# A change to a kernel

A Trainium2 kernel in Tile. Each change is traced through the code before it is run; then its result is given, and at the end why.

## The inputs

From the reference program:

~~~python
D_MODEL = 1024
BATCH = 1
SEQ = 512
DEPTH = 1
CHUNK = 64
CONV_CH = D_MODEL
CONV_K = 31
D_INNER = 2 * D_MODEL
HEAD_DIM = 64
N_HEADS = D_INNER // HEAD_DIM
N_GROUPS = 8
HEADS_PER_GROUP = N_HEADS // N_GROUPS
D_STATE = 128
SSM_CONV_K = 4
XBC_CH = D_INNER + 2 * N_GROUPS * D_STATE
FFN_HIDDEN = ((8 * D_MODEL // 3 + 255) // 256) * 256
RMS_EPS = 1e-6
LN_EPS = 1e-5
OFF_Z = 2 * CONV_CH
OFF_XBC = OFF_Z + D_INNER
OFF_DT = OFF_XBC + XBC_CH
OFF_GATE = OFF_DT + N_HEADS
IN_COLS = OFF_GATE + 2 * D_MODEL
kernel_name = "hybrid_conformer_ssd_block"
_drawn_inputs = setup_inputs
def setup_inputs(seed: int = 0) -> dict:
    key = jax.random.key(seed)
    ks = jax.random.split(key, 24)
    f32 = jnp.float32
    def nrm(k, shape, scale):
        return jax.random.normal(k, shape, f32) * scale
    def gain(k, n):
        return 1.0 + 0.05 * jax.random.normal(k, (DEPTH, n), f32)
    u = jax.random.uniform(ks[13], (DEPTH, N_HEADS), f32)
    dt0 = jnp.exp(u * (math.log(0.1) - math.log(1e-3)) + math.log(1e-3))
    dt_bias = dt0 + jnp.log(-jnp.expm1(-dt0))
    a_log = jnp.log(jax.random.uniform(ks[14], (DEPTH, N_HEADS), f32, 1.0, 16.0))
    return {
        "x": nrm(ks[0], (BATCH, SEQ, D_MODEL), 1.0),
        "mix_pre_g": gain(ks[1], D_MODEL),
        "w_in": nrm(ks[2], (DEPTH, D_MODEL, IN_COLS), D_MODEL ** -0.5),
        "gate_b": nrm(ks[3], (DEPTH, 2 * D_MODEL), 0.02),
        "glu_b": nrm(ks[4], (DEPTH, 2 * CONV_CH), 0.02),
        "conv_dw_w": nrm(ks[5], (DEPTH, CONV_K, CONV_CH), CONV_K ** -0.5),
        "conv_dw_b": nrm(ks[6], (DEPTH, CONV_CH), 0.02),
        "conv_ln_g": gain(ks[7], CONV_CH),
        "conv_ln_b": nrm(ks[8], (DEPTH, CONV_CH), 0.02),
        "conv_pw_w": nrm(ks[9], (DEPTH, CONV_CH, D_MODEL), CONV_CH ** -0.5),
        "conv_pw_b": nrm(ks[10], (DEPTH, D_MODEL), 0.02),
        "ssm_conv_w": nrm(ks[11], (DEPTH, SSM_CONV_K, XBC_CH), SSM_CONV_K ** -0.5),
        "ssm_conv_b": nrm(ks[12], (DEPTH, XBC_CH), 0.02),
        "dt_bias": dt_bias,
        "a_log": a_log,
        "d_skip": 1.0 + 0.1 * jax.random.normal(ks[15], (DEPTH, N_HEADS), f32),
        "ssm_norm_g": gain(ks[16], D_INNER),
        "ssm_out_w": nrm(ks[17], (DEPTH, D_INNER, D_MODEL), D_INNER ** -0.5),
        "w_out": nrm(ks[18], (DEPTH, D_MODEL, D_MODEL), D_MODEL ** -0.5),
        "mix_post_g": gain(ks[19], D_MODEL),
        "ffn_pre_g": gain(ks[20], D_MODEL),
        "w_gate_up": nrm(ks[21], (DEPTH, D_MODEL, 2 * FFN_HIDDEN), D_MODEL ** -0.5),
        "w_down": nrm(ks[22], (DEPTH, FFN_HIDDEN, D_MODEL), FFN_HIDDEN ** -0.5),
        "ffn_post_g": gain(ks[23], D_MODEL),
    }
def setup_inputs(seed=0):
    import zlib
    import numpy as np
    out = dict(_drawn_inputs(seed))
    spreads = {}
    factors = {'gate_b': 8.0,
     'glu_b': 5.604,
     'conv_dw_b': 3.211,
     'conv_ln_b': 6.83,
     'conv_pw_b': 4.181,
     'ssm_conv_b': 2.961}
    for name, (base, spread) in spreads.items():
        noise = np.random.default_rng([zlib.crc32(name.encode()), seed]).standard_normal(out[name].shape)
        drawn = base * np.exp(spread * noise) if base else spread * noise
        out[name] = jnp.asarray(drawn.astype(out[name].dtype))
    for name, factor in factors.items():
        out[name] = (out[name] * factor).astype(out[name].dtype)
    return out
~~~

## The kernel

This version passes the check below. Parts that the changes do not touch are left out, as marked.

~~~python
from contextlib import ExitStack
import numpy as np
import concourse.bass as bass
import concourse.tile as tile
from concourse import mybir
from concourse._compat import with_exitstack
from concourse.masks import make_identity, make_upper_triangular
F32 = mybir.dt.float32
F32R = mybir.dt.float32r
BF16 = mybir.dt.bfloat16
AF = mybir.ActivationFunctionType
ALU = mybir.AluOpType
PSUM = bass.MemoryType.PSUM
DRAM = bass.MemoryType.DRAM
P = 128
T = 512
NT = T // P
D = 1024
NK = D // P
DI = 2 * D
H = 32
HD = 64
G = 8
HG = H // G
GW = DI // G
KC = 31
KS = 4
FF = 2816
NF = FF // P
RMS_EPS = 1e-6
LN_EPS = 1e-5
OFF_Z = 2 * D
OFF_XBC = OFF_Z + DI
OFF_B = OFF_XBC + DI
OFF_C = OFF_B + G * P
OFF_DT = OFF_C + G * P
OFF_GATE = OFF_DT + H
PRM = [
# ... lines 39 to 51 left out
PRM_OFF = {}
# ... lines 53 to 56 left out
PRM_W = _o
FPG = PRM_OFF["ffn_pre_g"]
RAW_BUFS = 5
W_BUFS = 5
W_AHEAD = 3
NS = 9
EARLY = 3
DT2 = 5
VA_BUFS = 10
WARM = 10
RAW_AHEAD = 3
EARLY_U = 4
DMA_EVERY = 2
DMA_FROM = 8
NPAIR = 8
NCE = 3
NQ = NPAIR // 2
S_AHEAD = 4
R_AHEAD = 8
BLOCKS = ("s11", "s12", "s21", "s22")
TAPS_GLU = 12
TAPS = (6, 14, 18, 20, 20, 20, 20, 20)
TAPS_GATE = 10
ORDER = []
# ... lines 81 to 89 left out
ORDER += [("wo", _i) for _i in range(NK)]
ORDER += [("gu", 2 * _i) for _i in range(EARLY_U)] + [("gu", 2 * _i + 1) for _i in range(EARLY_U)]
ORDER += [("gu", _i) for _i in range(2 * EARLY_U, 2 * NF)]
ORDER += [("wd", _i) for _i in range(2 * NPAIR, NF)]
W_END = len(ORDER)
ORDER += [(_b, _j) for _b in BLOCKS for _j in range(NQ)]
def b3(ap, n):
    return ap.unsqueeze(len(ap.shape)).to_broadcast(list(ap.shape) + [n])
@with_exitstack
def block_kernel(ctx: ExitStack, tc: tile.TileContext, x, xT, prm, hp, gp, w, out):
    nc = tc.nc
    act, dve, pe, pool = nc.scalar, nc.vector, nc.tensor, nc.gpsimd
    cp = ctx.enter_context(tc.tile_pool(name="const", bufs=1))
    wp = ctx.enter_context(tc.tile_pool(name="wts", bufs=1))
    sm = ctx.enter_context(tc.tile_pool(name="small", bufs=1))
    place = ctx.enter_context(tc.tile_pool(name="place", bufs=1))
    place.tile([P, 40], F32, name="place")
    raws, split = {}, {}
    seq = {key: n for n, key in enumerate(ORDER)}
    def w_raw(n):
        if n < W_END and n not in raws:
            raws[n] = wp.tile([P, 1024], F32, tag="raw", bufs=RAW_BUFS, name=f"raw{n}")
            tc.keep_in_program_order(nc.sync.dma_start(raws[n], w[n]))
    def w_part(n, c):
        (hi, lo), src = split[n], raws[n]
        act.copy(hi[:, c], src[:, c])
        if n % DMA_EVERY == DMA_EVERY - 1 and DMA_FROM < n < seq[("gs", 0)]:
            act.activation(lo[:, c], hi[:, c].bitcast(F32), AF.Copy, scale=-1.0)
            pool.dma_start(lo[:, c], w[n][:, c].bitcast(F32R), accum_op=ALU.add)
        else:
            dve.tensor_tensor(out=lo[:, c], in0=src[:, c], in1=hi[:, c].bitcast(F32), op=ALU.subtract)
    def w_split(n, pool_=None, tags=None, bufs=2, parts=1):
        if n in split or n >= W_END:
            return
        for r in range(n, n + RAW_AHEAD):
            w_raw(r)
        tags, bufs = (tags, bufs) if tags else (("whi", "wlo"), W_BUFS)
        split[n] = [(pool_ or wp).tile([P, 1024], F32R, tag=tg, bufs=bufs, name=f"{tg}_{n}") for tg in tags]
        if parts == 1:
            w_part(n, slice(0, 1024))
    def w_get(*key):
        n = seq[key]
        for m in range(n, n + W_AHEAD + 1):
            w_split(m)
        return split[n]
    mark = {}
    def not_before(ins, first):
        edge = mybir.DependencyInfo(mybir.DependencyClass.NoSync, mybir.DependencyReason.DATA)
        tc.add_manual_dep(ins.ins, first.ins.name, edge, reason="spread")
    def mm3(ps, lh, ll, rh, rl, start, stop, more=False):
        mark["pe"] = pe.matmul(ps, lh, rh, start=start, stop=False, skip_group_check=more)
        pe.matmul(ps, lh, rl, start=False, stop=False, skip_group_check=more)
        pe.matmul(ps, ll, rh, start=False, stop=stop, skip_group_check=more)
    def power(out_, in_, mul, add, n):
        m = sm.tile([P, n], F32, tag=f"pm{n}", bufs=2, name="pm")
        pool.tensor_scalar(out=m, in0=in_, scalar1=mul, scalar2=add, op0=ALU.mult, op1=ALU.add)
        pool.tensor_tensor(out=out_, in0=m, in1=neg_half[:, :n], op=ALU.pow)
    ident = cp.tile([P, P], F32, name="ident")
    make_identity(nc, ident)
    neg_half = cp.tile([P, 4], F32, name="neg_half")
    pool.memset(neg_half, -0.5)
    prm_t = cp.tile([P, PRM_W], F32, name="prm_t")
    def col(name, i):
        o = PRM_OFF[name] + i
        return prm_t[:, o : o + 1]
    mid = ctx.enter_context(ExitStack())
    mix = ctx.enter_context(ExitStack())
    hp_pool = mix.enter_context(tc.tile_pool(name="hT", bufs=1, side="right"))
    hhi = hp_pool.tile([P, NK, T], F32R, tag="hi", name="hhi")
    hlo = hp_pool.tile([P, NK, T], F32R, tag="lo", name="hlo")
    hp_pool.tile([P, 16], F32, name="h_place")
    def proj(ps, wt, rhs=None):
        wh, wl = wt
        rhi, rlo = rhs or ([hhi[:, k, :] for k in range(NK)], [hlo[:, k, :] for k in range(NK)])
        for k in range(NK):
            c = slice(k * P, (k + 1) * P)
            mm3(ps, wh[:, c], wl[:, c], rhi[k], rlo[k], k == 0, k == NK - 1)
    sp = mid.enter_context(tc.tile_pool(name="mid", bufs=1))
    def va_tile(name):
        return sp.tile([P, T], F32, tag="va", bufs=VA_BUFS, name=name)
    def sg_tile(name):
        return sp.tile([P, T], F32, tag="sg", bufs=5, name=name)
    br = ctx.enter_context(ExitStack())
    ssd = br.enter_context(tc.tile_pool(name="ssd", bufs=1))
    dr = br.enter_context(tc.tile_pool(name="dr", bufs=1, space=DRAM))
    ps_ex = ctx.enter_context(ExitStack())
    ydp = ps_ex.enter_context(tc.tile_pool(name="ydp", bufs=1, space=PSUM))
    aux = ps_ex.enter_context(tc.tile_pool(name="aux", bufs=3, space=PSUM))
    mmp = ps_ex.enter_context(tc.tile_pool(name="mmp", bufs=3, space=PSUM))
    def mm_tile(name):
        return mmp.tile([P, T], F32, tag="mm", name=name)
    def aux_tile(name):
        return aux.tile([P, T], F32, tag="aux", name=name)
    def xbc_tile(name):
        return ssd.tile([P, T], F32, tag="xbc", bufs=7, name=name)
    def flat(a):
        return a.rearrange("p a b -> p (a b)")
    def in_order(ins):
        return tc.keep_in_program_order(ins)
    warm = cp.tile([P, 1], F32, name="warm")
    act.copy(warm, neg_half[:, :1])
    ps = aux_tile("warm_ps")
    for _ in range(WARM):
        in_order(pe.matmul(ps[:, :P], ident, ident, start=True, stop=True))
    in_order(nc.sync.dma_start(prm_t[:, :NK], prm[:, :NK]))
    xk = [(xbc_tile if k < 7 else va_tile)(f"xT{k}") for k in range(NK)]
    ehi = [sp.tile([P, T], F32R, tag=f"so{k}", name=f"ehi{k}") for k in range(NK)]
    eL = [ssd.tile([P, 4, T], F32R, tag="L", bufs=2, name=f"elo{k}") for k in range(2)]
    elo = [eL[k // 4][:, k % 4, :] for k in range(NK)]
    halves = [slice(0, 512), slice(512, 1024)]
    for n in range(2):
        raws[n] = wp.tile([P, 1024], F32, tag="raw", bufs=RAW_BUFS, name=f"raw{n}")
    def load(n, c):
        in_order(nc.sync.dma_start(raws[n][:, c], w[n][:, c]))
# ... lines 204 to 211 left out
    hp_t = ssd.tile([P, 3, H], F32, name="hp_t")
    in_order(nc.sync.dma_start(hp_t, hp))
    ones = ssd.tile([P, P], F32, name="ones")
    pool.memset(ones, 1.0)
    ssq = [ssd.tile([P, T], F32, tag=f"xd{n}", name=f"ssq{n}") for n in ("t", "ec")]
# ... lines 217 to 236 left out
    rb = sp.tile([P, T], F32, tag="rb", name="rb")
    nrm = sm.tile([P, NT], F32, tag="nrm", name="nrm")
    dgs = []
    def norm_x():
        ps = aux_tile("pss")
        for t in range(NT):
            for n in range(2):
                pe.matmul(ps[:, t : t + 1], ssq[n][:, t * P : (t + 1) * P], ones[:, :1], start=n == 0, stop=n == 1)
        act.copy(nrm, ps[:, :NT])
        power(nrm, nrm, 1.0 / D, RMS_EPS, NT)
        for t in range(NT):
            dgs.append(va_tile(f"dg{t}")[:, :P])
            dve.tensor_scalar(out=dgs[t], in0=ident, scalar1=nrm[:, t : t + 1], scalar2=None, op0=ALU.mult)
    def norm_to_all():
        ps = aux_tile("prb")
        with tc.issue_after(mark["pe"].ins):
            for t in range(NT):
                pe.matmul(ps[:, t * P : (t + 1) * P], ones, dgs[t], start=True, stop=True)
        act.copy(rb, ps)
    def norm_h():
        for k in range(NK):
            hk = va_tile(f"hk{k}")
            dve.scalar_tensor_tensor(out=hk, in0=xk[k], scalar=col("pre_g", k), in1=rb, op0=ALU.mult, op1=ALU.mult)
            act.copy(hhi[:, k, :], hk)
            dve.tensor_tensor(out=hlo[:, k, :], in0=hk, in1=hhi[:, k, :].bitcast(F32), op=ALU.subtract)
    tri = ssd.tile([P, P], F32, name="tri")
    make_upper_triangular(nc, tri, 1.0, diag=True)
    CH = NT * H
    dtt = ssd.tile([P, NT, H], F32, name="dtt")
    nacs = ssd.tile([P, NT, H], F32, name="nacs")
    eacs = ssd.tile([P, NT, H], F32, name="eacs")
    dec = ssd.tile([P, NT, H], F32, name="dec")
    cd = ssd.tile([P, NT, H], F32, name="cd")
    scr = dr.tile([H, NT, P], F32, name="scr")
    scratch = ssd.tile([P, 8, CH], F32, tag="y", bufs=2, name="scratch")
# ... lines 272 to 290 left out
    def running_sums():
        pcs = aux_tile("pcs")
        pe.matmul(pcs[:, :CH], tri, flat(ta), start=True, stop=True)
        act.copy(flat(acs), pcs[:, :CH])
        pend = aux_tile("pend")
        pe.matmul(pend[:, :CH], ones, flat(ta), start=True, stop=True)
        act.activation(flat(cd), pend[:, :CH], AF.Exp)
        act.activation(flat(eacs), flat(acs), AF.Exp)
# ... lines 299 to 306 left out
    def make_L(g):
        L = ssd.tile([P, HG, NT, P], F32, tag="L", bufs=2, name=f"L{g}")
# ... lines 309 to 320 left out
    def conv_some(n):
        for _ in range(min(n, len(taps))):
            not_before(taps.pop(0)(), mark["pe"])
    def tap(j, d):
        def go():
            if d == 0:
                va.append(va_tile(f"a{j}"))
                return act.activation(
                    va[j], vs[j], AF.Identity, scale=col("dw_w", j * KC + KC - 1), bias=col("dw_b", j)
                )
            return dve.scalar_tensor_tensor(
                out=va[j][:, d:], in0=vs[j][:, : T - d], scalar=col("dw_w", j * KC + KC - 1 - d),
                in1=va[j][:, d:], op0=ALU.mult, op1=ALU.add,
            )
        return go
    st = {}
    def proj_z0():
        z = ssd.tile([P, NT, GW], F32, tag="z", bufs=1, name="z0")
# ... lines 339 to 349 left out
    def gated(j, pv, pg, early):
        v, sg = va_tile(f"v{j}"), sg_tile(f"sg{j}")
        if early:
            dve.tensor_tensor(out=sg, in0=pg, in1=rb, op=ALU.mult)
            act.activation(sg, sg, AF.Sigmoid, bias=col("glu_b", NK + j))
            dve.tensor_tensor(out=v, in0=pv, in1=rb, op=ALU.mult)
            dve.scalar_tensor_tensor(out=v, in0=v, scalar=col("glu_b", j), in1=sg, op0=ALU.add, op1=ALU.mult)
        else:
            act.activation(sg, pg, AF.Sigmoid, bias=col("glu_b", NK + j))
            dve.scalar_tensor_tensor(out=v, in0=pv, scalar=col("glu_b", j), in1=sg, op0=ALU.add, op1=ALU.mult)
        vs.append(v)
        taps.extend([tap(j, d) for d in range(KC)])
    for j in range(NK):
# ... lines 363 to 365 left out
        if j == DT2:
            running_sums()
            L = {0: make_L(0)}
        if j == 1:
            pv, pg = [ydp.tile([P, T], F32, tag=f"yd{n}", name=f"p{n}_1") for n in range(2)]
# ... lines 371 to 373 left out
        if j == 0:
            for k in range(NK):
                for ps, n in ((pv, "val"), (pg, "glu")):
                    wh, wl = w_get(n, 0)
                    c = slice(k * P, (k + 1) * P)
                    in_order(pe.matmul(ps, wh[:, c], ehi[k], start=k == 0, stop=False))
                    pe.matmul(ps, wl[:, c], ehi[k], start=False, stop=False)
                    pe.matmul(ps, wh[:, c], elo[k], start=False, stop=k == NK - 1)
            first = pv, pg
            continue
# ... lines 384 to 388 left out
        if j == 1:
            norm_to_all()
            gated(0, *first, True)
            norm_h()
        gated(j, pv, pg, early)
        if j >= EARLY - 1:
            conv_some(TAPS_GLU)
    def conv4(ps, i, name):
        a = xbc_tile(name)
        act.activation(a, ps, AF.Identity, scale=col("ssm_w", i * KS + KS - 1), bias=col("ssm_b", i))
        for d in range(1, KS):
            dve.scalar_tensor_tensor(
                out=a[:, d:], in0=ps[:, : T - d], scalar=col("ssm_w", i * KS + KS - 1 - d),
                in1=a[:, d:], op0=ALU.mult, op1=ALU.add,
            )
        act.activation(a, a, AF.Silu)
        return a
    def proj_x(g, e):
        ps = mm_tile(f"px{g}_{e}")
        proj(ps, w_get("x", 2 * g + e))
        st.setdefault(g, {})[f"x{e}"] = conv4(ps, 2 * g + e, f"x{g}_{e}")
    def proj_bc(g, n):
        ps = mm_tile(f"p{n}{g}")
        proj(ps, w_get(n, g))
        st[g][n] = conv4(ps, (2 if n == "B" else 3) * G + g, f"{n}{g}")
    def proj_z(g):
        z = ssd.tile([P, NT, GW], F32, tag="z", bufs=1, name=f"z{g}")
# ... lines 416 to 427 left out
    def s1(g):
        s = st[g]
        hs = slice(HG * g, HG * (g + 1))
        xdt = ssd.tile([P, NT, HG, HD], F32, tag="xdt", name=f"xdt{g}")
        y = ssd.tile([P, NT, HG, HD], F32, tag="y", bufs=2, name=f"y{g}")
        xdec = ssd.tile([P, NT - 1, HG, HD], F32, tag="xdec", name=f"xdec{g}")
# ... lines 434 to 447 left out
        ps = ydp.tile([P, T], F32, tag="yd0", name=f"pBT{g}")
        for c in range(NT - 1):
            pe.transpose(ps[:, c * P : (c + 1) * P], s["B"][:, c * P : (c + 1) * P], ident)
        BT = ssd.tile([P, NT - 1, P], F32, tag="BT", name=f"BT{g}")
        act.copy(flat(BT), ps[:, : (NT - 1) * P])
        ps = ydp.tile([P, T], F32, tag="yd1", name=f"pcb{g}")
        for c in range(NT):
            tok = slice(c * P, (c + 1) * P)
            pe.matmul(ps[:, tok], s["B"][:, tok], s["C"][:, tok], start=True, stop=True)
        L = s["L"].rearrange("p h c l -> p h (c l)")
        dve.tensor_tensor(out=L, in0=L, in1=ps.unsqueeze(1).to_broadcast([P, HG, T]), op=ALU.mult)
        s.update(xdt=xdt, y=y, xdec=xdec, BT=BT)
    def s2(g):
        s = st[g]
        hs = slice(HG * g, HG * (g + 1))
        prev = ssd.tile([P, NT - 1, HG, HD], F32, tag="prev", name=f"prev{g}")
        tmp = ssd.tile([P, HG, HD], F32, tag="ptmp", bufs=2, name=f"ptmp{g}")
        pa, pb = aux_tile(f"pSa{g}"), aux_tile(f"pSb{g}")
        pS = [pa[:, :GW], pa[:, GW:], pb[:, :GW]]
        for c in range(NT - 1):
            pe.matmul(pS[c], s["BT"][:, c, :], s["xdec"][:, c].rearrange("p h d -> p (h d)"), start=True, stop=True)
        act.copy(prev[:, 0].rearrange("p h d -> p (h d)"), pS[0])
        for c in range(1, NT - 1):
# ... lines 471 to 474 left out
        yd = [ydp.tile([P, 2, HG, HD], F32, tag=f"yd{n}", name=f"yd{g}_{n}") for n in range(2)]
        for c in range(NT):
            for h in range(HG):
                pe.matmul(yd[c // 2][:, c % 2, h, :], s["L"][:, h, c, :], s["xdt"][:, c, h, :], start=True, stop=True)
        s.update(prev=prev, yd=yd)
    def s3(g):
# ... lines 481 to 487 left out
        for c in range(1, NT):
            pe.matmul(
                pY[c], s["C"][:, c * P : (c + 1) * P], s["prev"][:, c - 1].rearrange("p h d -> p (h d)"),
                start=True, stop=True,
            )
        yo = ssd.tile([P, NT - 1, HG, HD], F32, tag="yo", name=f"yo{g}")
# ... lines 494 to 504 left out
        ss = ssd.tile([P, NT], F32, tag="ss", bufs=2, name=f"ss{g}")
        rs = ssd.tile([P, NT], F32, tag="rs", bufs=2, name=f"rs{g}")
        for c in range(NT):
            jk = ssd.tile([P, GW], F32, tag="jk", name="jk")
# ... lines 509 to 513 left out
    def s4(g):
        s = st[g]
        yz = s["y"].rearrange("p c h d -> p c (h d)")
        if g % 2 == 0:
            ys[g // 2] = [ssd.tile([P, 4, T], F32R, tag=f"y{n}", name=f"y{n}{g}") for n in "hl"]
# ... lines 519 to 542 left out
    so = [sp.tile([P, T], F32, tag=f"so{i}", name=f"so{i}") for i in range(NK)]
    for g in range(G):
# ... lines 545 to 550 left out
        if g:
            s1(g - 1)
        st[g]["L"] = L.pop(g)
        proj_bc(g, "B")
# ... lines 555 to 570 left out
    def gate(n, i, out_):
        ps = mm_tile(f"p{n}{i}")
        proj(ps, w_get(n, i))
        act.activation(out_, ps, AF.Sigmoid, bias=col("gate_b", i + (NK if n == "gs" else 0)))
        gates[n, i] = out_
        conv_some(TAPS_GATE)
    def mul_s(i):
        dve.tensor_tensor(out=so[i], in0=so[i], in1=gates["gs", i], op=ALU.mult)
    gate("gs", 0, sg_tile("sgs0"))
    s4(G - 2)
    s1(G - 1)
    gate("gs", 1, sg_tile("sgs1"))
    s2(G - 1)
# ... lines 584 to 590 left out
    vp = mid.enter_context(tc.tile_pool(name="vT", bufs=1))
    vhi = vp.tile([P, NK, T], F32R, name="vhi")
    vlo = vp.tile([P, NK, T], F32R, name="vlo")
    gc = vp.tile([P, NK, T], F32, name="gc")
    def ln(t):
        tok = slice(t * P, (t + 1) * P)
        st6 = vp.tile([P, 2, 6], F32, tag="st6", bufs=2, name=f"st6{t}")
        mv = vp.tile([P, 2], F32, tag="mv", bufs=2, name=f"mv{t}")
        rs = vp.tile([P, 1], F32, tag="lrs", bufs=2, name=f"lrs{t}")
# ... lines 600 to 606 left out
        for b in range(2):
            xn = vp.tile([P, T], F32, tag="xn", bufs=6, name=f"lxn{t}_{b}")
# ... lines 609 to 612 left out
    def ln_back(t):
        tok = slice(t * P, (t + 1) * P)
        for b in range(2):
            xn = lxn[t, b]
            ps = ydp.tile([P, T], F32, tag=f"yd{b}", name=f"pv{t}_{b}")
            for j in range(4):
                pe.transpose(ps[:, j * P : (j + 1) * P], xn[:, j * P : (j + 1) * P], ident)
            for j in range(4):
                k = 4 * b + j
                act.activation(
                    va[k][:, tok], ps[:, j * P : (j + 1) * P], AF.Silu, scale=col("ln_g", k), bias=col("ln_b", k)
                )
# ... lines 625 to 642 left out
    mp = mix.enter_context(tc.tile_pool(name="mp", bufs=1, side="right"))
    M2 = T // 2
    mt = [[mp.tile([P, NK, M2], F32R, tag=f"m{n}{p}", name=f"m{n}{p}") for p in "hl"] for n in range(2)]
    mp.tile([P, 80], F32, name="mp_place")
# ... lines 647 to 651 left out
        dve.scalar_tensor_tensor(out=sg, in0=pw, scalar=col("pw_b", i), in1=gc[:, i, :], op0=ALU.add, op1=ALU.mult)
        dve.tensor_tensor(out=sg, in0=sg, in1=so[i], op=ALU.add)
        for n in range(2):
            (mh, ml), s_ = mt[n], sg[:, n * M2 : (n + 1) * M2]
            act.copy(mh[:, i, :], s_)
            dve.tensor_tensor(out=ml[:, i, :], in0=s_, in1=mh[:, i, :].bitcast(F32), op=ALU.subtract)
    ps_ex.close()
    mid.close()
    dr2 = ctx.enter_context(tc.tile_pool(name="dr2", bufs=1, space=DRAM))
    x2d = dr2.tile([T, D], F32, name="x2d")
    big = ctx.enter_context(tc.tile_pool(name="big", bufs=1, space=PSUM))
    idle, held = list(range(8)), {}
    def bank(name):
        held[name] = idle.pop(0)
        return big.tile([P, T], F32, tag=f"b{held[name]}", name=name)
    def give(*names):
        idle.extend(held.pop(n) for n in names)
    def tm_tiles(key):
        return [[bank(f"tm_{key}_{t}_{n}") for n in range(2)] for t in range(NT)]
    def tm_step(ps, t, k, nk, ah, al, wt, ns=(0, 1)):
        wh, wl = wt
        for n in ns:
            c = slice(n * T, (n + 1) * T)
            mm3(ps[t][n], ah, al, wh[:, c], wl[:, c], k == 0, k == nk - 1)
    def mean_sq(src, pool_, tag, n):
        ss = sm.tile([P, 1], F32, tag=f"ss{n}", bufs=2, name=f"ss{n}_{tag}")
        jk = pool_.tile([P, T], BF16, tag="jk", bufs=1, name=f"jk{n}_{tag}")
        mark["sq"] = act.activation(jk, src, AF.Square, scale=D**-0.5, accum_out=ss)
        return ss
    def factor(ss, tag):
        rs = sm.tile([P, 1], F32, tag="rs1", bufs=2, name=f"rs_{tag}")
        m = sm.tile([P, 1], F32, tag="pm1", bufs=2, name=f"pm_{tag}")
        dve.tensor_scalar(out=m, in0=ss[0], scalar1=ss[1], scalar2=RMS_EPS, op0=ALU.add, op1=ALU.add)
        pool.tensor_tensor(out=rs, in0=m, in1=neg_half[:, :1], op=ALU.pow)
        return rs
    def scale_of(srcs, pool_, tag):
        return factor([mean_sq(srcs[n], pool_, tag, n) for n in range(2)], tag)
    cols2 = [slice(0, T), slice(T, D)]
    h2 = ctx.enter_context(ExitStack())
    h2p = h2.enter_context(tc.tile_pool(name="h2", bufs=1))
    HB = T // 2
    KB = NK // 2
    h2p.tile([P, 48], F32, name="mov_place")
    MOV = ("b11", "b21", "b22", "t1", "t2", "t3", "t4")
    mov = {n: [h2p.tile([P, KB, HB], F32R, name=f"{n}{p}") for p in "hl"] for n in MOV}
    w2 = h2.enter_context(tc.tile_pool(name="w2", bufs=1))
    w2.tile([P, 80], F32, name="w2_place")
    pm = ExitStack()
    pmp = pm.enter_context(tc.tile_pool(name="pm", bufs=2, side="right"))
    gpost0 = pmp.tile([P, D], F32, bufs=1, name="gpost0")
    nc.scalar.dma_start(gpost0, gp[0].partition_broadcast(P))
    forms, hold = {}, []
    n_alloc = [NK]
    def pair_of_tiles():
        i = n_alloc[0]
        n_alloc[0] += 1
        pool_, tags = (wp, ("whi", "wlo")) if i % 8 in (0, 1, 2, 6, 7) else (w2, ("chi", "clo"))
        return [pool_.tile([P, 1024], F32R, tag=tg, bufs=W_BUFS if pool_ is wp else 3, name=f"{tg}_g{i}") for tg in tags]
    def g_raw(u, i):
        n = seq[("gu", 2 * u + i)]
        for r in range(n, min(n + RAW_AHEAD, seq[("wd", 2 * NPAIR)])):
            w_raw(r)
        return raws[n]
    def halve(names, u, src, room):
        hi, lo = room
        a_ = act.copy(hi, src)
        d_ = dve.tensor_tensor(out=lo, in0=src, in1=hi.bitcast(F32), op=ALU.subtract)
        if hold:
            not_before(a_, hold[0])
            not_before(d_, hold[1])
        for i, n in enumerate(names):
            c = slice(i * T, (i + 1) * T)
            forms[u, n] = hi[:, c], lo[:, c]
    def prep_a(u, room=None):
        if u < NF and (u, "a11") not in forms:
            halve(("a11", "a12"), u, g_raw(u, 0), room or pair_of_tiles())
    def prep_s(u):
        if u >= NF or (u, "s1") in forms:
            return
        ra, rb_ = g_raw(u, 0), g_raw(u, 1)
        (a11, a12), (a21, a22) = [(r[:, :T], r[:, T:]) for r in (ra, rb_)]
        s1_ = w2.tile([P, T], F32, tag="s1", bufs=2, name=f"s1_{u}")
        dve.tensor_tensor(out=s1_, in0=a21, in1=a22, op=ALU.add)
        dve.tensor_tensor(out=a21, in0=a11, in1=a21, op=ALU.add)
        dve.tensor_tensor(out=a11, in0=s1_, in1=a11, op=ALU.add)
        dve.tensor_tensor(out=a12, in0=a11, in1=a12, op=ALU.add)
        halve(("s2", "s4"), u, ra, pair_of_tiles())
        halve(("s1",), u, s1_, [w2.tile([P, T], F32R, tag=tg, bufs=2, name=f"{tg}_{u}") for tg in ("dhi", "dlo")])
        halve(("s3", "a22"), u, rb_, pair_of_tiles())
    def product(ps, u, wn, mn, start):
        wh, wl = forms[u, wn]
        mh, ml = mov[mn]
        for k in range(KB):
            c = slice(k * P, (k + 1) * P)
            mm3(ps, wh[:, c], wl[:, c], mh[:, k], ml[:, k], start and k == 0, k == KB - 1, not start)
    xrs, xgs = {}, {}
    res = {}
    def residual_half(t, n, ps):
        if n == 0:
            xr = pmp.tile([P, D], F32, tag="xr", name=f"xr{t}")
            nc.scalar.dma_start(xr, x[t * P : (t + 1) * P, :])
            res[t] = xr, pmp.tile([P, D], F32, tag="mg", bufs=1, name=f"mg{t}"), []
        _, mg, ss = res[t]
        ss.append(mean_sq(ps, pmp, f"a{t}", n))
        dve.tensor_tensor(out=mg[:, cols2[n]], in0=ps, in1=gpost0[:, cols2[n]], op=ALU.mult)
    def residual(t):
        xr, mg, ss = res[t]
        rs = factor(ss, f"a{t}")
        ss = []
        for n, c in enumerate(cols2):
            dve.scalar_tensor_tensor(out=xr[:, c], in0=mg[:, c], scalar=rs, in1=xr[:, c], op0=ALU.mult, op1=ALU.add)
            ss.append(mean_sq(xr[:, c], pmp, f"b{t}", n))
        rs = factor(ss, f"b{t}")
        dg = pmp.tile([P, P], F32, tag="dg", name=f"dg{t}")
        mark["dg"] = dve.tensor_scalar(out=dg, in0=ident, scalar1=rs, scalar2=None, op0=ALU.mult)
        xrs[t] = xr, dg
        nc.scalar.dma_start(x2d[t * P : (t + 1) * P, :], xr)
    def transposed(t):
        tok = slice((t // 2) * P, (t // 2 + 1) * P)
        xr, dg = xrs[t]
        xg = []
        give(*[f"tm_wo_{t}_{n}" for n in range(2)])
        for n in range(2):
            pt = bank(f"ptr{t}_{n}").rearrange("p (k q) -> p k q", k=KB)
            for k in range(KB):
                pe.matmul(pt[:, k, :], xr[:, (KB * n + k) * P : (KB * n + k + 1) * P], dg, start=True, stop=True)
            tg = dict(tag=f"xg{t}{n}", bufs=1) if t % 2 == 0 else dict(tag=f"xg{n}", bufs=1)
            xg.append(pmp.tile([P, KB, P], F32, name=f"xg{t}_{n}", **tg))
            if n == 0:
                dve.tensor_tensor(
                    out=xg[n], in0=pt, in1=b3(prm_t[:, FPG + KB * n : FPG + KB * n + KB], P), op=ALU.mult
                )
            else:
                for k in range(KB):
                    act.activation(xg[n][:, k], pt[:, k], AF.Copy, scale=prm_t[:, FPG + KB + k : FPG + KB + k + 1])
        def halved(name, src, sign=1.0):
            hi, lo = [m[:, :, tok] for m in mov[name]]
            if sign > 0:
                mark["act"] = act.copy(hi, src)
                mark["dve"] = dve.tensor_tensor(out=lo, in0=src, in1=hi.bitcast(F32), op=ALU.subtract)
            else:
                act.activation(hi, src, AF.Copy, scale=-1.0)
                dve.scalar_tensor_tensor(
                    out=lo, in0=src, scalar=-1.0, in1=hi.bitcast(F32), op0=ALU.mult, op1=ALU.subtract
                )
        give(*[f"ptr{t}_{n}" for n in range(2)])
        if t % 2 == 0:
            halved("b11", xg[0])
            halved("b21", xg[1])
            xgs[t] = xg
            return
        b11, b21 = xgs[t - 1]
        t1, t2 = [pmp.tile([P, KB, P], F32, tag=f"t{i}", bufs=1, name=f"t{i}_{t}") for i in (1, 2)]
        dve.tensor_tensor(out=t1, in0=b11, in1=xg[0], op=ALU.subtract)
        dve.tensor_tensor(out=t2, in0=t1, in1=xg[1], op=ALU.add)
        halved("t2", t2, -1.0)
        halved("t1", t1)
        dve.tensor_tensor(out=t1, in0=xg[1], in1=xg[0], op=ALU.subtract)
        halved("t3", t1)
        dve.tensor_tensor(out=t2, in0=t2, in1=b21, op=ALU.subtract)
        halved("b22", xg[1])
        halved("t4", t2)
    for k in range(2, NK):
        w_split(wo0 + k, *((wp, ("whi", "wlo")) if k > 5 else (w2, ("chi", "clo"))), W_BUFS if k > 5 else 3)
    ps = tm_tiles("wo")
    steps = [(t, k) for k in range(4) for t in (0, 1)] + [(t, k) for t in (0, 1) for k in range(4, NK)]
    steps += [(2, k) for k in range(NK)]
    last_steps = [(n, k) for n in range(2) for k in range(NK)]
    def wo_step(t, k, ns):
        (mh, ml), tok = mt[t // 2], slice(t % 2 * P, (t % 2 + 1) * P)
        tm_step(ps, t, k, NK, mh[:, k, tok], ml[:, k, tok], split[wo0 + k], ns)
    for t, k in steps:
        wo_step(t, k, (0, 1))
        if k == NK - 1:
            for n in range(2):
                residual_half(t, n, ps[t][n])
            residual(t)
        if (t, k) == (2, 1):
            transposed(0)
            first_room = [mp.tile([P, 2, 1024], F32R, tag=f"m0{p}", name=f"a01{p}") for p in "hl"]
            for u in range(2):
                prep_a(u, [m[:, u] for m in first_room])
        if (t, k) == (2, 5):
            transposed(1)
    for n, k in last_steps:
        wo_step(3, k, (n,))
        if k == NK - 1:
            residual_half(3, n, ps[3][n])
        if (n, k) == (1, 2):
            with tc.issue_after(mark["pe"].ins):
                transposed(2)
            hold += [mark["act"], mark["dve"]]
            prep_a(2)
            prep_a(3)
            hold.clear()
    residual(3)
    X, Y, V = {}, {}, {}
    def first(u):
        xy = bank(f"xy{u}")
        X[u], Y[u] = xy[:, :HB], xy[:, HB:]
        product(X[u], u, "a11", "b11", True)
        product(Y[u], u, "a12", "b21", False)
    raw4 = mp.tile([P, 2, 1024], F32, tag="m1h", name="raw4")
    room4 = mp.tile([P, 2, 1024], F32R, tag="m1l", name="room4")
    nc.scalar.dma_start(raw4[:, 0], w[seq[("gu", 2 * EARLY_U)]])
    prep_s(0)
    first(0)
    first(1)
    hold += [mark["sq"], mark["dg"]]
    halve(("a11", "a12"), EARLY_U, raw4[:, 0], [room4[:, i] for i in range(2)])
    first(2)
    transposed(3)
    first(3)
    first(4)
    pm.close()
    mix.close()
    fp = ctx.enter_context(tc.tile_pool(name="f", bufs=1, side="right"))
    f32 = fp.tile([P, NF, T], F32, name="f32")
    ce = ctx.enter_context(tc.tile_pool(name="ce", bufs=1, side="right"))
    h2e = ctx.enter_context(tc.tile_pool(name="h2e", bufs=2, side="right"))
    sg = {}
    c1, c2 = slice(0, HB), slice(HB, T)
    def add(to, ps):
        dve.tensor_tensor(out=to, in0=ps, in1=to, op=ALU.add)
    def second(u):
        f, e = u // 2, u % 2
        if e == 0:
            dst = sg[f] = [h2e.tile([P, T], F32, tag=f"sg{i}", bufs=2, name=f"sg{f}_{i}") for i in range(2)]
        else:
            dst = [f32[:, 2 * f + i, :] for i in range(2)]
        act.copy(dst[0][:, c1], X[u])
        add(dst[0][:, c1], Y[u])
        product(X[u], u, "s2", "t2", False)
        act.copy(dst[0][:, c2], X[u])
        V[u] = bank(f"v{u}")[:, :HB]
        product(V[u], u, "s1", "t1", True)
        act.copy(dst[1][:, c2], V[u])
        product(X[u], u, "s3", "t3", False)
        add(dst[1][:, c2], X[u])
        return dst
    def third(u, dst):
        f, e = u // 2, u % 2
        product(V[u], u, "s4", "b22", False)
        add(dst[0][:, c2], V[u])
        product(X[u], u, "a22", "t4", False)
        give(f"xy{u}", f"v{u}")
        if e == 0:
            act.activation(dst[0], dst[0], AF.Silu)
            act.activation(dst[1][:, c2], dst[1][:, c2], AF.Silu, scale=-1.0)
            act.activation(dst[1][:, c1], X[u], AF.Silu, scale=-1.0)
            return
        g1, g2 = sg[f]
        dve.tensor_tensor(out=dst[0], in0=dst[0], in1=g1, op=ALU.mult)
        for c, src in ((c2, dst[1][:, c2]), (c1, X[u])):
            dve.scalar_tensor_tensor(
                out=dst[1][:, c], in0=src, scalar=-1.0, in1=g2[:, c], op0=ALU.mult, op1=ALU.mult
            )
    chain = {}
    def piece_of(b, j):
        return w[seq[(b, j)]]
    def chain_read(j):
        if j < NCE:
            chain[j] = [(ce.tile([P, 1024], F32, name=f"chain{j}"), slice(0, 1024))]
        else:
            chain[j] = [
                (h2e.tile([P, T], F32, tag=f"sg{i}", bufs=2, name=f"chain{j}_{i}"), slice(i * T, (i + 1) * T))
                for i in range(2)
            ]
        for t, c in chain[j]:
            tc.keep_in_program_order(nc.sync.dma_start(t, piece_of("s11", j)[:, c]))
    prev = None
    for u in range(NF):
        if u == 1:
            hold.clear()
        if u == NF - 4:
            for j in range(NCE):
                chain_read(j)
        if u == NF - 1:
            chain_read(NCE)
        prep_s(u)
        prep_a(u + 1)
        prep_s(u + 1)
        if u > EARLY_U:
            first(u)
        if prev is not None:
            third(u - 1, prev)
        prev = second(u)
    h2_last = prev
    PRODUCTS = (("p1", "x"), ("p5", "v"), ("p6", "x"), ("p3", "v"), ("p7", "x"), ("p2", "y"), ("p4", "x"))
    jobs = [(p, j) for p, _ in PRODUCTS for j in range(NQ)] + [("d", k) for k in range(2 * NPAIR, NF)]
    w_forms, f_forms, room, read = {}, {}, {}, {}
    def w_room(n):
        if n >= NQ:
            pool_, tags, bufs = ((wp, ("whi", "wlo"), W_BUFS), (room["pf"], ("phi", "plo"), 4))[n % 9 in (0, 2, 4, 6)]
        else:
            pool_, tags, bufs = wp, ("whi", "wlo"), W_BUFS
        return [pool_.tile([P, 1024], F32R, tag=tg, bufs=bufs, name=f"{tg}_s{n}") for tg in tags]
    def f_room(n):
        if room:
            return [room["pf"].tile([P, 1024], F32R, tag=tg, bufs=4, name=f"{tg}{n}") for tg in ("fh", "fl")]
        return pair_of_tiles()
    def raw_read(p, j):
        key = (p, j)
        if key in read or p not in ("p3", "p2"):
            return
        b = {"p3": "s22", "p2": "s21"}[p]
        t = read[key] = wp.tile([P, 1024], F32, tag="raw", bufs=RAW_BUFS, name=f"raw_{p}_{j}")
        tc.keep_in_program_order(nc.scalar.dma_start(t, piece_of(b, j)))
    def chain_add(b, j):
        for t, c in chain[j]:
            pool.dma_start(t, piece_of(b, j)[:, c], accum_op=ALU.add)
    def w_form(n):
        p, j = jobs[n]
        if n in w_forms:
            return
        if p == "d":
            w_split(seq[("wd", j)])
            w_forms[n] = split[seq[("wd", j)]]
            return
        raw_read(p, j)
        hi, lo = w_forms[n] = w_room(n)
        for src, c in [(read[p, j], slice(0, 1024))] if (p, j) in read else chain[j]:
            act.copy(hi[:, c], src)
            dve.tensor_tensor(out=lo[:, c], in0=src, in1=hi[:, c].bitcast(F32), op=ALU.subtract)
        if p in ("p1", "p5"):
            chain_add({"p1": "s12", "p5": "s22"}[p], j)
        if p == "p3":
            read["p7", j] = src
            pool.dma_start(src, piece_of("s12", j), accum_op=ALU.add)
        if p == "p2":
            for t, c in chain[j]:
                dve.tensor_tensor(out=t, in0=t, in1=read[p, j][:, c], op=ALU.add)
    def f_form(n):
        p, j = jobs[n]
        q = j // 2
        if (p, q) in f_forms:
            return
        if p == "d":
            hi, lo = [t.rearrange("p (k t) -> p k t", k=2) for t in f_room(n)]
            src, sign = f32[:, 2 * q : 2 * q + 2, :], 1.0
        else:
            hi, lo = [t.rearrange("p (k t) -> p k t", k=4) for t in f_room(n)]
            ka, kb = slice(4 * q, 4 * q + 4), slice(NPAIR + 4 * q, NPAIR + 4 * q + 4)
            a11, a12, a21, a22 = f32[:, ka, c1], f32[:, kb, c1], f32[:, ka, c2], f32[:, kb, c2]
            s = room["s"][:, ka] if room else None
            if p == "p5":
                dve.tensor_tensor(out=s, in0=a22, in1=a21, op=ALU.subtract)
            elif p == "p6":
                dve.tensor_tensor(out=a21, in0=a11, in1=a21, op=ALU.add)
                dve.tensor_tensor(out=s, in0=a21, in1=a22, op=ALU.subtract)
            elif p == "p3":
                dve.tensor_tensor(out=s, in0=a12, in1=s, op=ALU.subtract)
            src = {"p1": a11, "p5": s, "p6": s, "p3": s, "p7": a21, "p2": a12, "p4": a22}[p]
            sign = -1.0 if p in ("p1", "p7") else 1.0
        f_forms[p, q] = hi, lo
        act.activation(hi, src, AF.Copy, scale=sign)
        if sign > 0:
            dve.tensor_tensor(out=lo, in0=src, in1=hi.bitcast(F32), op=ALU.subtract)
        else:
            dve.scalar_tensor_tensor(out=lo, in0=src, scalar=-1.0, in1=hi.bitcast(F32), op0=ALU.mult, op1=ALU.subtract)
    f_form(0)
    for j in range(2):
        w_form(j)
    third(NF - 1, h2_last)
    h2.close()
    pf = ctx.enter_context(tc.tile_pool(name="pf", bufs=1))
    room["pf"] = pf
    gpost1 = pf.tile([P, D], F32, name="gpost1")
    nc.scalar.dma_start(gpost1, gp[1].partition_broadcast(P))
    room["s"] = pf.tile([P, NPAIR, HB], F32, name="s")
    ev = {(n, r): pf.tile([P, T], F32, name=f"ev{n}{r}") for n in ("p1", "p5", "p6") for r in range(2)}
    banks = {}
    def acc(name, r):
        if (name, r) not in banks:
            banks[name, r] = bank(f"s{name}{r}")
            return banks[name, r], True
        return banks[name, r], False
    def step(name, r, lh, ll, rh, rl, stop):
        b_, new = acc(name, r)
        mm3(b_, lh, ll, rh, rl, new, stop, True)
    def prepare(n):
        for m in range(n, min(n + S_AHEAD + 1, len(jobs))):
            f_form(m)
            w_form(m)
        for m in range(n, min(n + R_AHEAD + 1, NQ * len(PRODUCTS))):
            raw_read(*jobs[m])
    for n, (p, j) in enumerate(jobs[: NQ * len(PRODUCTS)]):
        if n == 0:
            for m in range(2, NQ):
                w_form(m)
        prepare(n)
        name = dict(PRODUCTS)[p]
        (fh, fl), (wh, wl) = f_forms[p, j // 2], w_forms[n]
        for e in range(2):
            c, k = slice(e * T, (e + 1) * T), 2 * (j % 2) + e
            for r in range(2):
                tok = slice(r * P, (r + 1) * P)
                step(name, r, fh[:, k, tok], fl[:, k, tok], wh[:, c], wl[:, c], j == NQ - 1 and e == 1)
        if j == NQ - 1:
            for r in range(2):
                if p in ("p1", "p5", "p6"):
                    act.copy(ev[p, r], banks[name, r])
                elif p == "p7":
                    dve.tensor_tensor(out=ev["p5", r], in0=banks[name, r], in1=ev["p5", r], op=ALU.add)
            if p == "p7":
                x2 = f32[:, :NPAIR, :].rearrange("p (t n) d -> p t (n d)", t=NT)
                tc.keep_in_program_order(nc.sync.dma_start(x2, x2d.rearrange("(t p) d -> p t d", p=P)))
    NAME = {(0, 0): "y", (0, 1): "v", (1, 0): "x", (1, 1): "z"}
    def d_step(t, k, n):
        m = len(jobs) - NF + k
        (fh, fl), (wh, wl) = f_forms["d", k // 2], w_forms[m]
        i, r = t % 2, t // 2
        tok, c = slice((2 * i + r) * P, (2 * i + r + 1) * P), slice(n * T, (n + 1) * T)
        step(NAME[i, n], r, fh[:, k % 2, tok], fl[:, k % 2, tok], wh[:, c], wl[:, c], k == NF - 1)
    last = 5
    for k in range(2 * NPAIR, NF - last):
        prepare(len(jobs) - NF + k)
        for t in range(NT):
            for n in range(2):
                d_step(t, k, n)
    prepare(len(jobs) - last)
    def store(t, mg, rs):
        for n, c in enumerate(cols2):
            dve.scalar_tensor_tensor(
                out=x2[:, t, c], in0=mg[n], scalar=rs, in1=x2[:, t, c], op0=ALU.mult, op1=ALU.add
            )
            (nc.sync if n == 0 else nc.scalar).dma_start(out[t * P : (t + 1) * P, c], x2[:, t, c])
    for t in range(NT):
        i, r = t % 2, t // 2
        mg, sq = {}, {}
        for n in (1, 0):
            for k in range(NF - last, NF):
                d_step(t, k, n)
            b_ = banks[NAME[i, n], r]
            if (i, n) == (1, 0):
                sq[n] = mean_sq(b_, pf, f"c{t}", n)
# ... lines 1088 to 1098 left out
def _feature_major(wt, cols):
    return wt[:, cols].reshape(NK, P, -1).transpose(1, 0, 2).reshape(P, -1)
# ... lines 1101 to 1132 left out
    def cols(v):
        return v.reshape(-1, P).T
# ... lines 1135 to 1152 left out
def kernel(**inputs):
    import concourse.bacc as _bacc
    from concourse.bass_utils import run_bass_kernel_spmd as _run
    nc = _bacc.Bacc("TRN2", target_bir_lowering=False, num_devices=1, dynamic_dma_scratch_size=1024)
    arrays, args = {}, []
    for name, a in _layout({k: np.asarray(v) for k, v in inputs.items()}).items():
        a = np.ascontiguousarray(a)
        arrays[f"in_{name}"] = a
        args.append(nc.dram_tensor(f"in_{name}", a.shape, mybir.dt.from_np(a.dtype), kind="ExternalInput").ap())
    o = nc.dram_tensor("out_0", (T, D), F32, kind="ExternalOutput").ap()
# ... lines 1163 to 1167 left out
~~~

## The check

Each version is built for the chip and then run in the instruction-level simulator with its race detector on. The run must end, and the outputs must be finite and agree with the reference within bounds. A version can fail by a data race, a semaphore race, a deadlock, NaN or inf, wrong values, a read of memory that it has not written, or a refusal by the build. The simulator fills memory that was never written with NaN and refuses most reads of bytes that still belong to an earlier tile. Tile gives a tile its slot at its first write; tiles of one tag take their slots in the order in which the code first writes them, while other ready work may be reordered; a deadlock over slots is found when the kernel is built.

## Change 1, to the kernel above

~~~diff
--- before.py
+++ after.py
@@ -849,8 +849,11 @@
     def first(u):
         xy = bank(f"xy{u}")
         X[u], Y[u] = xy[:, :HB], xy[:, HB:]
+        if u > EARLY_U:
+            yv = bank(f"v{u}")
+            Y[u], V[u] = yv[:, :HB], yv[:, HB:]
         product(X[u], u, "a11", "b11", True)
-        product(Y[u], u, "a12", "b21", False)
+        product(Y[u], u, "a12", "b21", u in V)
     raw4 = mp.tile([P, 2, 1024], F32, tag="m1h", name="raw4")
     room4 = mp.tile([P, 2, 1024], F32R, tag="m1l", name="room4")
     nc.scalar.dma_start(raw4[:, 0], w[seq[("gu", 2 * EARLY_U)]])
@@ -883,8 +886,9 @@
         add(dst[0][:, c1], Y[u])
         product(X[u], u, "s2", "t2", False)
         act.copy(dst[0][:, c2], X[u])
-        V[u] = bank(f"v{u}")[:, :HB]
-        product(V[u], u, "s1", "t1", True)
+        if u not in V:
+            V[u] = bank(f"v{u}")[:, :HB]
+        product(V[u], u, "s1", "t1", u <= EARLY_U)
         act.copy(dst[1][:, c2], V[u])
         product(X[u], u, "s3", "t3", False)
         add(dst[1][:, c2], X[u])
~~~

### Trace

1. Hunk 1, in `first(u)`: for `u > EARLY_U` (u = 5..21) a second bank, named `v{u}`, is popped. `Y[u]` becomes its columns 0..255 and `V[u]` its columns 256..511; `X[u]` stays in columns 0..255 of `xy{u}`. The start argument of the Y product becomes `u in V`. Hunk 2, in `second(u)`: the bank is taken there only if `u not in V`, and the s1 product starts only for `u <= EARLY_U`. Pool touched: `big`, tags `b0..b7`, [128,512] F32, 2 KiB each. SBUF is unchanged.

2. Are there enough banks? `tm_tiles("wo")` takes all 8. `transposed(0..2)` each give 2, pop 2 and give 2, leaving 6 idle. `first(0)`, `first(1)`, `first(2)` leave 3; `transposed(3)` brings 5; `first(3)`, `first(4)` leave 3. Loop, u=0: `second(0)` leaves 2. u=1: `third(0)` gives `xy0`, `v0` (4), `second(1)` leaves 3. After u=2, 3, 4 the count is 4, 5, 6. u=5: `first(5)` pops two (4), `third(4)` restores 6, `second(5)` pops none. u=6..21 repeat 6, 4, 6. `third(21)` leaves 8, and `acc` later needs x, v, y, z times two, exactly 8. `idle.pop(0)` never meets an empty list.

3. Do the names agree at release? `give(f"xy{u}", f"v{u}")` pops both keys; for u≥5 `v{u}` was entered by `first`, for u≤4 by `second`. Each is entered once and popped once.

4. Which start values result? u=0..4: `u in V` is False when `first` runs, because `second(u)` comes later, so Y continues in X's bank as before; in `second`, `u not in V` makes the bank and `u <= EARLY_U` is True. u=5 and u=21: Y starts with True and s1 with False. No u gets the wrong branch, and `V[u]` exists under that name before its product.

5. Does s1 without a start accumulate stale data in V? The bank held earlier tiles, so old bits may be set in columns 256..511. Y's first matmul at k=0 has `start=True`. By the Trainium skill's PSUM page, it clears the written bits over the whole 2 KiB bank in the quadrants written. `wh[:, c]` has 128 columns, so all four quadrants are covered. The remaining Y matmuls set bits only on columns 0..255. The first s1 matmul therefore finds clear bits and overwrites; the next eleven of its 4×3 add. Sum correct.

6. Could Y's start land after V writes and lose a partial sum? The code issues Y in `first(u)`, then `add(dst[0][:, c1], Y[u])`, then s1. Y and V share one tile and bank, and the framework serialises two engines in one bank: the DVE read follows Y's writes, and PE's V write follows that read. PE pairs keep queue order, and the skill's TensorE page has matmuls completing in program order. The start precedes V.

7. Is Y read before V overwrites anything? V uses disjoint columns, and Y's only reader is that `add`. The DVE read and the PE write in the same bank are kept apart by the serialisation of step 6, so no bank collision follows. In `third`, s4 adds to V after `act.copy(dst[1][:, c2], V[u])`, the same ordering as for X.

8. X now lies alone in its bank for u≥5. Its start at a11 sets bits in columns 0..255, and s2, s3, a22 add with False. X no longer waits for Y's reader, which X does not need: `act.copy(dst[0][:, c1], X[u])` still precedes s2. X's right half is never read.

9. Group checks: Y runs with `more=False`, starting at k=0 and stopping at k=3, complete before it is read. Earlier tenants of the bank ended on `stop=True`. V's s1 has `more=True`, so the check is skipped, as it is for s2 in X.

10. Slot waits: at u=5 the two pops take banks given in earlier trips, whose last readers were emitted already. The reads of `X[u]` after `give` in `third(u-1)` come before the next `bank()` call. The tile `v{u}` is first written by Y after X's product, and no release depends on a later first write. No cycle appears.

11. Operands: Y and V are F32 PSUM slices of 256 columns inside one bank; DVE and ACT each read a single PSUM input. These are legal.

12. The riskiest access is s1 with no start on V; `product(Y[u], u, "a12", "b21", u in V)` closes it by clearing that bank first. No fault was found, so the version is expected to finish with matching values.

Verdict before the run: it passes the check (chance of passing: 94 in 100).

### Result

The version passed the check.

## Why change 1 passed

A near version read memory that it had not written, or went out of bounds:

~~~text
RuntimeError: Attempt to read data for psum tensor v5_6964 (id: 268) accessed memory that's potentially conflicting with
  - v1_6632 (line 666, id: 263)
~~~

From that version to this one:

~~~diff
--- before.py
+++ after.py
@@ -854,5 +854,5 @@
             Y[u], V[u] = yv[:, :HB], yv[:, HB:]
         product(X[u], u, "a11", "b11", True)
-        product(Y[u], u, "a12", "b21", False)
+        product(Y[u], u, "a12", "b21", u in V)
     raw4 = mp.tile([P, 2, 1024], F32, tag="m1h", name="raw4")
     room4 = mp.tile([P, 2, 1024], F32R, tag="m1l", name="room4")
@@ -889,5 +889,5 @@
         if u not in V:
             V[u] = bank(f"v{u}")[:, :HB]
-        product(V[u], u, "s1", "t1", True)
+        product(V[u], u, "s1", "t1", u <= EARLY_U)
         act.copy(dst[1][:, c2], V[u])
         product(X[u], u, "s3", "t3", False)
~~~

The rule comes from the Trainium skill's PSUM page: a matmul without `first_mm` adds wherever a written bit is set, and a starting matmul clears the bits of its whole bank in the quadrants it writes.

The riskiest place is the first Y matmul for u ≥ 5, now in a bank that X's start does not touch. `product(Y[u], u, "a12", "b21", u in V)` starts it there. That start also clears columns 256..511, so s1 with `u <= EARLY_U` False overwrites first and then adds.

The near version passed `False` for Y and `True` for s1. Replaying `idle.pop(0)` and `give` puts both `v1` and `v5` in `b5`, with no tenant between. The s1 and s4 products for u=1 left set bits and sums in columns 0..255, exactly where Y of u=5 lands. The message names that pair, `v5` against `v1`; the refused read is likely the accumulating read of Y's first matmul, since the message names no instruction. s1's later `True` came too late for Y.

In the kernel before the change, Y shared `xy{u}` and X's start had cleared that bank. On a chip the near version would, by the page's rule, add u=1's sums to Y; not run.

The trace in hindsight. Step 5 decided it, with step 4's start values: Y's start clears the whole bank before s1. Recounts agree: 22 units, so u = 5..21; idle counts 6, 3, 5, 3, then 2, 3, 4, 5, 6, then 6, 4, 6; twelve matmuls in s1. Step 9 rests on a guess about what `skip_group_check` does; the run settles that this use is accepted. The pass also bears out step 10, which found no cycle in the slot waits, for this build. The trace did not work out which earlier tile shares the bank of `v5`; it is `v1`, in `b5`.

To carry over. When an accumulation moves from a shared PSUM bank to its own, find which matmul now clears that bank: unless the region is memset to 0 and no matmul starts, the first one issued there must start, and a later group in disjoint columns of the same bank, in the quadrants that start wrote and with the group check skipped as in step 9, may then go without a start.
